# A change to a kernel

A Trainium2 kernel in Tile. Each change is traced through the code before it is run; then its result is given, and at the end why.

## The inputs

From the reference program:

~~~python
D_MODEL = 2048
BATCH = 1
SEQ = 256
DEPTH = 1
A_HEADS = 4
A_DK = 256
A_DV = 512
B_HEADS = 16
B_DK = 128
B_DV = 128
CONV_K = 5
CHUNK = 64
N_BRANCH = 2
D_FF = -(-8 * D_MODEL // (3 * 256)) * 256
EPS = 1e-6
ADA_SCALE = 0.5
A_QK = A_HEADS * A_DK
A_V = A_HEADS * A_DV
B_QKV = 2 * B_HEADS * B_DK + B_HEADS * B_DV
B_V = B_HEADS * B_DV
IN_SIZES = (
    A_QK,
    A_QK,
    A_V,
    A_V,
    2 * A_HEADS,
    2 * A_HEADS,
    B_QKV,
    B_V,
    2 * B_HEADS,
    2 * B_HEADS,
    N_BRANCH * D_MODEL,
)
IN_SPLITS = tuple(int(s) for s in np.cumsum(IN_SIZES)[:-1])
D_IN = int(sum(IN_SIZES))
kernel_name = 'hybrid_mlstm_gdn_bidir_block'
_drawn_inputs = setup_inputs
def setup_inputs(seed: int = 0) -> dict:
    key = jax.random.key(seed)
    ks = jax.random.split(key, 24)
    f32 = jnp.float32
    nrm = lambda k, shape, s: jax.random.normal(k, shape, f32) * s
    gain = lambda k, shape: 1.0 + 0.02 * jax.random.normal(k, shape, f32)
    dt = jnp.exp(jax.random.uniform(ks[10], (DEPTH, 2, B_HEADS), f32, np.log(1e-3), np.log(1e-1)))
    return {
        'x': nrm(ks[0], (BATCH, SEQ, D_MODEL), 1.0),
        'c': nrm(ks[1], (BATCH, D_MODEL), 1.0),
        'ada_w': nrm(ks[2], (DEPTH, D_MODEL, 6 * D_MODEL), ADA_SCALE * D_MODEL ** -0.5),
        'ada_b': nrm(ks[3], (DEPTH, 6 * D_MODEL), 0.02),
        'norm_mix_w': gain(ks[4], (DEPTH, D_MODEL)),
        'w_in': nrm(ks[5], (DEPTH, D_MODEL, D_IN), D_MODEL ** -0.5),
        'mlstm_b_i': nrm(ks[6], (DEPTH, 2, A_HEADS), 0.1),
        'mlstm_b_f': jnp.linspace(3.0, 6.0, A_HEADS, dtype=f32) + nrm(ks[7], (DEPTH, 2, A_HEADS), 0.1),
        'mlstm_norm_w': gain(ks[8], (DEPTH, A_V)),
        'gdn_conv_w': nrm(ks[9], (DEPTH, CONV_K, B_QKV), CONV_K ** -0.5),
        'gdn_A_log': jnp.log(jax.random.uniform(ks[11], (DEPTH, 2, B_HEADS), f32, 1.0, 16.0)),
        'gdn_dt_bias': dt + jnp.log(-jnp.expm1(-dt)),
        'gdn_norm_w': gain(ks[12], (DEPTH, B_V)),
        'w_branch_a': nrm(ks[13], (DEPTH, A_V, D_MODEL), A_V ** -0.5),
        'w_branch_b': nrm(ks[14], (DEPTH, B_V, D_MODEL), B_V ** -0.5),
        'w_out': nrm(ks[15], (DEPTH, D_MODEL, D_MODEL), D_MODEL ** -0.5),
        'norm_ffn_w': gain(ks[16], (DEPTH, D_MODEL)),
        'w_gate_up': nrm(ks[17], (DEPTH, D_MODEL, 2 * D_FF), D_MODEL ** -0.5),
        'w_down': nrm(ks[18], (DEPTH, D_FF, D_MODEL), D_FF ** -0.5),
        'norm_final_w': gain(ks[19], (D_MODEL,)),
    }
def setup_inputs(seed=0):
    import zlib
    import numpy as np
    out = dict(_drawn_inputs(seed))
    spreads = {}
    factors = {'norm_mix_w': 8.0,
     'mlstm_b_i': 8.0,
     'mlstm_norm_w': 8.0,
     'gdn_A_log': 3.093,
     'gdn_norm_w': 8.0,
     'norm_ffn_w': 8.0,
     'norm_final_w': 2.913}
    for name, (base, spread) in spreads.items():
        noise = np.random.default_rng([zlib.crc32(name.encode()), seed]).standard_normal(out[name].shape)
        drawn = base * np.exp(spread * noise) if base else spread * noise
        out[name] = __import__('jax').numpy.asarray(drawn.astype(out[name].dtype))
    for name, factor in factors.items():
        out[name] = (out[name] * factor).astype(out[name].dtype)
    return out
~~~

## The kernel

This version passes the check below. Parts that the changes do not touch are left out, as marked.

~~~python
from contextlib import ExitStack
import numpy as np
import concourse.bass as bass
import concourse.tile as tile
from concourse import mybir
from concourse._compat import with_exitstack
F32 = mybir.dt.float32
F32R = mybir.dt.float32r
AF = mybir.ActivationFunctionType
ALU = mybir.AluOpType
PSUM = bass.MemoryType.PSUM
P = 128
T = 256
D = 2048
KB = D // P
EPS = 1e-6
NH_A, DK_A, DV_A = 4, 256, 512
NH_B, DK_B = 16, 128
# ... lines 19 to 21 left out
GRP = 4
N0 = 4 + 3 * GRP
# ... lines 24 to 33 left out
CS_ID = 128
# ... lines 35 to 42 left out
def hybrid_block(ctx: ExitStack, tc: tile.TileContext, xr, nfr, crow, pk_d, cst_d, ada2, ada4, win0, winb, wint, wba, wbb, wo, wgu, wd, out, dbg=None):
    nc = tc.nc
    V, S, G, PE = nc.vector, nc.scalar, nc.gpsimd, nc.tensor
    def pool(stack, name, bufs=1, **kw):
# ... lines 47 to 49 left out
    rows_p = pool(ctx, "rows")
# ... lines 51 to 55 left out
    def big(p, dt, name):
        return p.tile([P, KB, T], dt, tag="b16", name=name)
    def order(ins, yes=True):
        return tc.keep_in_program_order(ins) if yes else ins
    def gps(name):
        return g_ps.tile([P, 512], F32, tag="g", name=name)
    row_c = crp.tile([P, D + 2], F32, name="crow")
# ... lines 63 to 65 left out
    c1 = st.tile([1, D], F32, tag="raw", bufs=3, name="c1")
    S.dma_start(c1, crow.unsqueeze(0))
    S.dma_start(cst[:, CS_ID : CS_ID + P], cst_d[:, CS_ID : CS_ID + P])
    pkn = cp.tile([P, KB], F32, name="pkn")
    S.dma_start(pkn, pk_d[:, PK_NMIX : PK_NFFN])
    S.dma_start(cst[:, CS_SGN:], cst_d[:, CS_SGN:])
    ident = cst[:, CS_ID : CS_ID + P]
# ... lines 73 to 78 left out
    mods = cp.tile([P, 2, 2, KB], F32R, name="mods")
    epsc = cp.tile([P, 1], F32, name="epsc")
    V.memset(epsc, EPS)
    mod = cp.tile([P, 64], F32, name="mod")
    V.memset(row_c[:, D:], 1.0)
# ... lines 84 to 88 left out
    def ask():
        part, b = unasked.pop(0)
        home = homes.pop(0)
        raw = home.tile([P, D], F32, tag="ada", name=f"ada{part}_{b}")
        order(nc.sync.dma_start(raw, ada4[part - 2, b]))
        asked.append([part, b, raw, home, 0])
    def add():
        part, b, raw, home, _ = asked.pop(0)
        homes.append(home)
        c = (part - 2) * KB + b
        order(V.scalar_tensor_tensor(raw, raw, 1.0, row_c[:, :D], ALU.mult, ALU.mult, accum_out=mod[:, c : c + 1]))
        if b == KB - 1:
            c, o = slice((part - 2) * KB, (part - 1) * KB), PK_ADAB + part * KB
            V.tensor_tensor(mod[:, c], mod[:, c], pk[:, o : o + KB], ALU.add)
    def ada_parts(*parts):
        unasked.extend((part, b) for part in parts for b in range(KB))
    def raw_tile(shape, name):
        return st.tile(shape, F32, tag="raw", bufs=3, name=name)
    behind = []
    def settle(keep=0, only=None):
        now = [f for f in behind if only is None or f.__name__ == only]
        for f in now[: len(now) - keep]:
            behind.remove(f)
# ... lines 112 to 118 stand in the diff
                ask()
            add()
            n -= 1
    def pump():
        count[0] += 1
        for a in asked:
            a[-1] += 1
        if every[0] and count[0] % every[0] == 0:
            owed[0] = 1
        more = bool(unasked and every[0] and homes)
        if asked and owed[0] and asked[0][-1] > 2 and not held[0]:
            owed[0] = 0
            add()
        if more:
            ask()
    def fjob(name, src, done):
        ps = acc_ps.tile([P, 512], F32, tag="acc", name=f"acc_{name}")
        o = ps[:, :T]
        raw = raw_tile([P, KB, P], f"raw_{name}")
        nc.sync.dma_start(raw, src)
        for k0 in range(0, KB, 8):
            wh = st.tile([P, 8, P], F32R, tag="wh", bufs=3, name=f"wh_{name}_{k0}")
# ... lines 141 to 147 stand in the diff
                PE.matmul(o, wh[:, k], woven(hl[:, kk]), start=False, stop=False)
                PE.matmul(o, wl[:, k], woven(hh[:, kk]), start=False, stop=kk == KB - 1)
            pump()
            if k0:
                done(o.rearrange("p (c h) -> p h c", h=2))
            yield True
    def woven(a, n=2):
        return a.rearrange("p (h c) -> p c h", h=n)
    def tjob(name, chunks, xh, xl, done, early=0, by_token=None, steps=1, late=2, lead=None, parts=((0, slice(0, 512)), (1, slice(0, 512)))):
        raws = {}
        def halves(u, k0):
            if u not in raws:
                raws[u] = raw_tile([P, 4, 512], f"raw_{name}_{u}")
                nc.sync.dma_start(raws[u], chunks[u])
            home = lead if lead and not u else st
            wh = home.tile([P, 2, 512], F32R, tag="wh", bufs=2 if home is lead else 3, name=f"wh_{name}_{u}_{k0}")
# ... lines 164 to 170 stand in the diff
        for i, q in enumerate(todo[:early]):
            made.append(halves(*q))
            if steps > 1 or i == early - 1:
                yield True
        ps = [acc_ps.tile([P, 512], F32, tag="acc", name=f"acc_{name}_{t}") for t in range(2)]
        last = 4 * len(chunks) - 1
        if by_token:
            ends, todo = todo[-late:], todo[:-late]
        if lead:
            for t in range(2):
                for k in range(4):
                    hi, lo = (woven(a[:, k % 2]) for a in made[k // 2])
# ... lines 183 to 191 stand in the diff
        for n, (u, k0) in enumerate(todo):
            wh, wl = made.pop(0) if made else halves(u, k0)
            for k in range(2):
                kk = 4 * u + k0 + k
                for t in range(2):
                    c = slice(t * P, (t + 1) * P)
                    order(PE.matmul(ps[t], xh[:, kk, c], woven(wh[:, k]), start=kk == 0, stop=False), early and steps > 1)
                    PE.matmul(ps[t], xl[:, kk, c], woven(wh[:, k]), start=False, stop=False)
                    PE.matmul(ps[t], xh[:, kk, c], woven(wl[:, k]), start=False, stop=kk == last)
            pump()
            if k0:
                if u == len(chunks) - 1:
                    done(ps)
            yield True
            if early and steps > 1:
                if n + early < len(todo):
                    made.append(halves(*todo[n + early]))
                yield True
        if by_token:
            w = [halves(*q) for q in ends]
            by_token()
            for i, (t, part) in enumerate(parts):
# ... lines 214 to 217 left out
                for k in range(2 * late):
                    kk = last + 1 - 2 * late + k
                    wh, wl = (woven(a[:, k % 2])[:, part.start // 2 : part.stop // 2] for a in w[k // 2])
                    PE.matmul(o, xh[:, kk, c], wh, start=i == 2 and not k, stop=False)
                    PE.matmul(o, xl[:, kk, c], wh, start=False, stop=False)
                    PE.matmul(o, xh[:, kk, c], wl, start=False, stop=kk == last)
# ... lines 224 to 226 left out
        for _ in job:
            pass
    fills = []
    def fill(n=1):
        while n and fills:
            if next(fills[0], None):
                n -= 1
            else:
                fills.pop(0)
    def split(hi, lo, v):
        S.activation(hi, v, AF.Copy)
        V.tensor_tensor(lo, v, hi.bitcast(F32), ALU.subtract)
    bT = cp.tile([P, 2, 32], F32, name="bT")
    eT = cp.tile([P, 2, 2, 8], F32, name="eT")
    mT = cp.tile([P, 2, 2, 8], F32, name="mT")
    alpha_d = tc.dram_tile([2, NH_B, T], F32, name="alpha_d")
    mal_d = tc.dram_tile([2, NH_A, T], F32, name="mal_d")
    kq_d = [tc.dram_tile([4, P, T], F32, name=f"kq_d{h}") for h in range(NH_A)]
    v_d = [tc.dram_tile([P, 2, 512], F32, name=f"v_d{h}") for h in range(NH_A)]
    o_d = [tc.dram_tile([P, 2, 512], F32, name=f"o_d{h}") for h in range(NH_A)]
    ma_d = [tc.dram_tile([P, 2, 512], F32, name=f"ma_d{g}") for g in range(4)]
# ... lines 248 to 254 stand in the diff
    fr = pool(sf, "fr", side="right")
    Dm = cst[:, CS_D : CS_D + 384]
    heads, parts = {}, {}
    npad = [0]
    NB = 6
    NP_ = 4
    pads = []
    for i in range(NP_):
        pd = fr.tile([P, T + 4], F32, name=f"pad{i}")
        G.memset(pd, 0.0)
        pads.append(pd)
    als = {}
    def decay_load(h):
        al = als[h] = fr.tile([P, 2, T + 8], F32, tag="al", bufs=2, name=f"al{h}")
        order(G.memset(al[:, :, 0:8], 0.0))
        order(G.dma_start(al[:, :, 8:], alpha_d[:, h].partition_broadcast(P)))
    def gdn_conv(h, j, ps, pin=False):
# ... lines 272 to 282 left out
        if ps is not None:
            S.activation(pd[:, 2 : T + 2].rearrange("p (h c) -> p h c", h=2), ps, AF.Copy)
        settle(1)
        cv = fr.tile([P, T], F32, tag="cv", bufs=2, name=f"cv{h}_{j}")
        S.activation(cv, pd[:, 2 : T + 2], AF.Copy, scale=w[2])
        for i in (0, 1, 3, 4):
            order(V.scalar_tensor_tensor(cv, pd[:, i : i + T], w[i], cv, ALU.mult, ALU.add), pin)
# ... lines 290 to 302 left out
    def keep_f(dst, name):
        def done(ps):
            ev = evp.tile([P, T], F32, tag="evf", bufs=2, name=f"ev_{name}")
            S.activation(ev.rearrange("p (h c) -> p h c", h=2), ps, AF.Copy)
            S.dma_start(dst, ev)
        return done
    def z_job(g, early=0):
# ... lines 310 to 313 left out
        return tjob(f"z{g}", [wint[g, u] for u in range(4)], hh, hl, done, early)
    def b_job(h, j):
        return fjob(f"b{h}_{j}", winb[3 * (h - GRP) + j], lambda ps: gdn_conv(h, j, ps))
    def a_qk(h, j):
        return fjob(f"a{h}_{j}", winb[36 + 4 * h + j], keep_f(kq_d[h][j], f"a{h}_{j}"))
    def a_vo(i, h):
        return tjob(
            f"{'vo'[i]}{h}", [wint[4 + 4 * i + h, u] for u in range(4)], hh, hl,
            keep((v_d, o_d)[i][h], (AF.Copy, AF.Sigmoid)[i], f"{'vo'[i]}{h}"),
# ... lines 323 to 331 left out
    def evict(o):
        if o <= 3 * GRP:
            S.activation(pads[(o - 1) % NP_][:, 2 : T + 2], first[o], AF.Copy)
    def gates(w0, zz, first):
        evict(1)
        order(V.tensor_scalar(zz, first[0], pk[:, PK_GB : PK_GB + 1], sgn, ALU.add, ALU.mult))
# ... lines 338 to 341 left out
        order(S.activation(u, u, AF.Exp, scale=-1.0))
# ... lines 343 to 347 left out
        order(V.tensor_scalar(den, u, 2.0, None, ALU.add))
# ... lines 349 to 351 left out
        G.memset(tr, 0.0)
# ... lines 353 to 362 left out
        for c in (15, 13, 11, 9):
            V.scalar_tensor_tensor(poly, poly, 2.0 / c, s2, ALU.add, ALU.mult)
# ... lines 365 to 367 left out
        for c in (7, 5, 3):
            V.scalar_tensor_tensor(poly, poly, 2.0 / c, s2, ALU.add, ALU.mult)
        V.scalar_tensor_tensor(poly, poly, 2.0, u, ALU.add, ALU.mult)
        sp = w0.tile([P, T], F32, name="sp")
        V.scalar_tensor_tensor(sp, zz, 0.0, poly, ALU.max, ALU.add)
        V.tensor_scalar(sp, sp, ea, -1.0, ALU.mult, ALU.mult)
        def factors():
            order(S.activation(s2[32:64], sp[32:64], AF.Exp))
            G.dma_start(alpha_d.rearrange("d h t -> (d h) t"), s2[32:64])
# ... lines 377 to 382 left out
        G.memset(mm[64:72], 0.0)
        R = slice(64, 72)
        V.tensor_tensor_scan(mm[R, 0, 1:], fi[R], zz[R], 0.0, ALU.add, ALU.max)
        V.tensor_tensor_scan(mm[R, 1, 0:T][:, ::-1], fi[R, ::-1], zz[R, ::-1], 0.0, ALU.add, ALU.max)
        ex = w0.tile([P, 2, 3, T], F32, name="ex")
        for v, (cur, prev) in enumerate(((mm[R, 0, 1:], mm[R, 0, 0:T]), (mm[R, 1, 0:T], mm[R, 1, 1:]))):
            V.tensor_tensor(ex[R, v, 0], fi[R], prev, ALU.add)
            V.tensor_tensor(ex[R, v, 0], ex[R, v, 0], cur, ALU.subtract)
            V.tensor_scalar(ex[R, v, 1], cur, -1.0, None, ALU.mult)
            V.tensor_tensor(ex[R, v, 2], zz[R], cur, ALU.subtract)
            yield
        def weights():
            order(S.activation(ex[R], ex[R], AF.Exp))
            for v in range(2):
                r0 = 64 + 4 * v
                G.dma_start(mal_d[v], ex[r0 : r0 + 4, v, 0])
# ... lines 399 to 403 left out
        ev0 = w0.tile([P, D + 2], F32, tag="ra", bufs=5, name="ev0")
        for j in range(3):
            S.activation(ev0[:, j * T : (j + 1) * T], first[13 + j], AF.Copy)
# ... lines 407 to 409 left out
        ptr = gps("ptr")
        for v in range(2):
            for t in range(2):
                c0 = (v * 2 + t) * P
                PE.transpose(ptr[:, c0 : c0 + P], tr[:, v, t * P : (t + 1) * P], ident)
# ... lines 415 to 420 left out
    with ExitStack() as s0:
        w0 = pool(s0, "w0")
        x = w0.tile([P, KB, T], F32, name="x")
        ss = w0.tile([P, 2], F32, name="ssx")
        rows = w0.tile([P, T], F32, name="rows")
        xt = []
        for t in range(2):
            xt.append(w0.tile([P, D + 2], F32, tag="ra", bufs=5, name=f"xt{t}"))
            order(nc.sync.dma_start(xt[t][:, :D], xr[:, t]))
        junk = hl.rearrange("p b t -> p (b t)")
        c_row(0)
        order(S.activation(junk[:, :D], xt[0][:, :D], AF.Square, accum_out=ss[:, 0:1]))
# ... lines 433 to 435 left out
        order(S.activation(ss, ss, AF.Sqrt, bias=epsc, scale=1.0 / D))
        def spans(b):
            return (slice(0, 1024), slice(1024, D + 2)) if b == KB - 1 else (slice(0, D + 2),)
        def loads(b):
            ra = [w0.tile([P, D + 2], F32, tag="ra", bufs=5, name=f"ra{b}_{i}") for i in range(2)]
            raw = st.tile([P, N0, P], F32, tag="raw", bufs=3, name=f"raw0_{b}")
# ... lines 442 to 444 left out
            n = 4 if b == KB - 1 else N0
            for o in range(0, N0, n):
                order(nc.sync.dma_start(raw[:, o : o + n], win0[b, :, o : o + n]))
            return ra, raw
        def scale(b, ra):
# ... lines 450 to 452 left out
        def summed(b, rows, f, m):
            cs = spans(b)
            for i, c in enumerate(cs):
                order(V.scalar_tensor_tensor(rows[:, c], rows[:, c], f, row_c[:, c], ALU.mult, ALU.mult, accum_out=m[:, i : i + 1]))
            if len(cs) > 1:
                order(V.tensor_tensor(m[:, 0:1], m[:, 0:1], m[:, 1:2], ALU.add))
        def spread(b):
            order(V.tensor_tensor(x[:, b], x[:, b], rows, ALU.mult))
        ra, raw = loads(0)
        m2 = scale(0, ra)
        order(V.reciprocal(ss, ss))
        dg = w0.tile([P, T], F32, name="dgx")
        for t in range(2):
            order(V.tensor_scalar(dg[:, t * P : (t + 1) * P], ident, ss[:, t : t + 1], None, ALU.mult))
        summed(0, ra[1], 1.0, m2[:, 1])
        for b2 in range(KB // 2):
            px = gps(f"pxx{b2}")
            for e in range(2):
                for t in range(2):
                    order(PE.transpose(px[:, e * T + t * P : e * T + (t + 1) * P], xt[t][:, (2 * b2 + e) * P : (2 * b2 + e + 1) * P], ident))
            order(S.activation(x[:, 2 * b2 : 2 * b2 + 2], px.rearrange("p (e t) -> p e t", e=2), AF.Copy))
        prow = acc_ps.tile([P, 512], F32, tag="acc", name="prow")
        order(PE.matmul(prow[:, :T], ones, dg, start=True, stop=True))
        order(S.activation(rows, prow[:, :T], AF.Copy))
        order(S.activation(w0.tile([P, 1], F32, name="warm"), ones1, AF.Exp))
        banks = [acc_ps.tile([P, 512], F32, tag="acc", name=f"first{i}") for i in range(4)]
        banks += [gps(f"first{i}") for i in range(4, 8)]
# ... lines 480 to 483 left out
        for b in range(KB):
            if b:
                ra, raw = loads(b)
                m2 = scale(b, ra)
# ... lines 488 to 491 left out
            order(S.activation(x[:, b], x[:, b], AF.Identity, scale=m2[:, 0, 0:1], bias=m2[:, 1, 0:1]))
            order(S.activation(hh[:, b], x[:, b], AF.Copy))
            if b < KB - 1:
                spread(b + 1)
            for bb in ((b - 1,) if b < KB - 1 else (b - 1, b)):
                if bb >= 0:
                    order(V.tensor_tensor(hl[:, bb], x[:, bb], hh[:, bb].bitcast(F32), ALU.subtract))
            for o in range(N0 if b < KB - 1 else 4):
                PE.matmul(
                    first[o], raw[:, o], x[:, b], start=b == 0 and o % 2 == 0, stop=b == KB - 1 and o % 2 == 1
                )
        wh = [st.tile([P, 8, P], F32R, tag="wh", bufs=3, name=f"wh_first{i}") for i in range(2)]
        wl = [st.tile([P, 8, P], F32R, tag="wl", bufs=3, name=f"wl_first{i}") for i in range(2)]
        for o0 in range(4, N0, 4):
            w = [a[o0 // 8][:, o0 % 8 : o0 % 8 + 4] for a in (wh, wl)]
            order(S.activation(w[0], raw[:, o0 : o0 + 4], AF.Copy))
            order(V.tensor_tensor(w[1], raw[:, o0 : o0 + 4], w[0].bitcast(F32), ALU.subtract))
            for o in range(o0, o0 + 4):
                PE.matmul(first[o], w[0][:, o - o0], hh[:, KB - 1], start=False, stop=False)
                PE.matmul(first[o], w[0][:, o - o0], hl[:, KB - 1], start=False, stop=False)
                PE.matmul(first[o], w[1][:, o - o0], hh[:, KB - 1], start=False, stop=o % 2 == 1)
# ... lines 513 to 515 left out
        next(opened)
        silu = behind.pop()
        zj = z_job(0, 2)
        next(zj)
# ... lines 520 to 522 left out
        for i, _ in enumerate(opened):
            fill(2 if i in (2, 3, 4, 6, 8, 9, 10) else 1)
# ... lines 525 to 532 left out
    for a in ccs + [X, UL]:
        G.memset(a, 0.0)
    uus = {}
    def gdn_phase1(h):
# ... lines 537 to 540 left out
        def decay():
            af, ab = al[:, 0, 8:], al[:, 1, 8:]
            for o, a, m in (
                (dec[:, 0, 0:256], af, Dm[:, 128:384]),
                (dec[:, 0, 256:384], af[:, P:], ident),
                (dec[:, 1, 0:256][:, ::-1], ab[:, ::-1], Dm[:, 0:256][:, ::-1]),
                (dec[:, 1, 256:384][:, ::-1], ab[:, 0:P][:, ::-1], ident[:, ::-1]),
            ):
                order(V.tensor_tensor_scan(o, a, m, 0.0, ALU.mult, ALU.add), not h)
# ... lines 550 to 553 left out
        S.activation(kh, kq, AF.Copy)
        V.tensor_tensor(kl, kq, kh.bitcast(F32), ALU.subtract)
        sq = fr.tile([P, 2, T], F32, tag="sqkq", bufs=1, name=f"sqkq{h}")
        S.activation(sq, kq, AF.Square)
        vps = gps(f"vps{h}")
        for t in range(2):
            PE.transpose(vps[:, t * P : (t + 1) * P], vf[:, t * P : (t + 1) * P], ident)
        for c in range(4):
            PE.matmul(
                vps[:, 256 + c : 257 + c], sq[:, c // 2, (c % 2) * P : (c % 2 + 1) * P], ones1, start=True, stop=True
# ... lines 564 to 571 left out
        S.activation(nn[:, 0:4], vps[:, 256:260], AF.Sqrt, bias=epsc)
# ... lines 573 to 580 left out
        for t in range(2):
            S.activation(vv[:, t], vps[:, t * P : (t + 1) * P], AF.Copy, scale=nn[:, t : t + 1])
# ... lines 583 to 585 left out
        at = bk.tile([P, 2, 384], F32, tag="at", bufs=NB, name=f"at{h}")
        for t in range(2):
            ks = gps(f"ks{h}_{t}")
# ... lines 589 to 599 left out
            if t == 0:
                V.tensor_tensor(gg[:, 0], kk[:, P:], dec[:, 0, P:256], ALU.mult)
                V.tensor_tensor(at[:, 0, 0:256], qk, dec[:, 0, 0:256], ALU.mult)
                V.tensor_tensor(at[:, 1, 256:384], qk[:, 0:P], dec[:, 1, 256:384], ALU.mult)
            else:
                V.tensor_tensor(gg[:, 1], kk[:, 0:P], dec[:, 1, 0:P], ALU.mult)
                V.tensor_tensor(at[:, 0, 256:384], qk[:, P:], dec[:, 0, 256:384], ALU.mult)
                V.tensor_tensor(at[:, 1, 0:256], qk, dec[:, 1, 0:256], ALU.mult)
        V.transpose(mi[:, 2:4].rearrange("p t c -> p (t c)"), mb.rearrange("p t c -> p (t c)"))
        g, hl_ = divmod(h, GRP)
        if g not in uus:
            uus[g] = bk.tile([64, 32, 32], F32, tag="uu", bufs=1, name=f"uu{g}")
        inst = inst_d[g][16 * hl_ : 16 * hl_ + 16]
        for b in range(4):
            order(G.dma_start(
                inst[4 * b : 4 * b + 4].rearrange("x j i -> j x i"), mi[32 * b : 32 * b + 32, :, 32 * b : 32 * b + 32]
            ), b)
# ... lines 617 to 623 stand in the diff
        def corners():
            for b in range(4):
                r0, c0 = 32 * b, 32 * (b ^ 1)
                order(S.activation(cc[r0 : r0 + 32, 0, :, c0 : c0 + 32], (mb if b % 2 else mi)[r0 : r0 + 32, 0:2, c0 : c0 + 32], AF.Copy))
            for b in range(2):
                r0, c0 = 64 * b, 64 * (b ^ 1)
                order(S.activation(cc[r0 : r0 + 64, 1, :, c0 : c0 + 64], (mb if b else mi)[r0 : r0 + 64, 0:2, c0 : c0 + 64], AF.Copy))
        behind.append(corners)
        heads[h] = (cc, gg, at, vv, r4, sg3)
        yield
# ... lines 634 to 644 stand in the diff
            order(V.tensor_tensor(
                t3,
                uu[:, 0:i, i : i + 1].broadcast_to([64, i, w]),
                uu[:, i : i + 1, i + 1 :].broadcast_to([64, i, w]),
                ALU.mult,
            ))
# ... lines 651 to 665 stand in the diff
        def mix(dst, a, ca, b, cb):
            order(V.tensor_scalar(dst, b, cb, None, ALU.mult))
            order(V.scalar_tensor_tensor(dst, a, ca, dst, ALU.mult, ALU.add))
        mix(R[:, 0], Ft, even, Bt, odd)
        mix(R[:, 1], B_, even, F_, odd)
        yield
        for i, ab in enumerate(((Ft, Bt), (B_, F_))):
            for b in range(4):
                r = slice(32 * b, 32 * b + 32)
                order(S.activation(X[r, i, :, b % 2], ab[b // 2][r], AF.Copy))
            yield
        for i, a in enumerate((F_, B_)):
            for b in range(4):
                r = slice(32 * b, 32 * b + 32)
                if i:
                    order(V.tensor_copy(UL[r, i, :, r], a[r]))
                else:
                    order(S.activation(UL[r, i, :, r], a[r], AF.Copy))
            yield
    def gdn_phase2(g, p):
# ... lines 686 to 691 left out
        p1 = gps(f"p1_{g}_{p}")
# ... lines 693 to 701 left out
        p2 = gps(f"p2_{g}_{p}")
# ... lines 703 to 707 left out
        S.activation(X4[32:64, 1, :, hs, 0], m4(E_[32:64]), AF.Copy)
        S.activation(X4[64:96, 1, :, hs, 1], m4(E_[64:96]), AF.Copy)
        S.activation(X4[32:64, 0, :, hs, 0], m4(Et[0:32]), AF.Copy)
        S.activation(X4[64:96, 0, :, hs, 1], m4(Et[96:128]), AF.Copy)
        yield
        p3 = gps(f"p3_{g}_{p}")
# ... lines 714 to 721 left out
        for b in range(4):
            c = 32 * (b ^ 1)
            S.activation(UL4[32 * b : 32 * b + 32, b % 2, :, hs, c : c + 32], m4(E_[32 * b : 32 * b + 32]), AF.Copy)
        yield
        p4 = gps(f"p4_{g}_{p}")
        for i, (t, e) in enumerate(te):
            PE.matmul(p4[:, i * 64 : (i + 1) * 64], pt1[:, i], X[:, 1, 4 * t + 2 * p + e], start=True, stop=True)
        S.activation(UL4[0:64, 0, :, hs, 64:128], m4(p4[0:64, 0 : 2 * P]), AF.Copy)
# ... lines 730 to 734 left out
        def apply(name, rhs, t0, t1):
            ps = pair4(gps(f"{name}_{g}_{p}"))
# ... lines 737 to 739 left out
            for e in range(2):
                sg3 = hd[e][5]
                S.activation(z[:, e, t0], ps[:, e, 0], AF.Copy, scale=sg3[:, t0, 0:1])
                S.activation(z[:, e, 2 + t1], ps[:, e, 1], AF.Copy, scale=sg3[:, t1, 1:2])
        apply("pa", lambda e: hd[e][3], 0, 1)
        yield
        pb = pair4(gps(f"pb_{g}_{p}"))
        for e in range(2):
            for i in range(2):
                PE.matmul(pb[:, e, i], hd[e][1][:, i], z[:, e, 3 * i], start=True, stop=True)
            V.tensor_tensor(r[:, e], hd[e][3][:, ::-1], pb[:, e], ALU.subtract)
# ... lines 751 to 753 left out
        po2 = gps(f"po_{g}_{p}")
        px = gps(f"px_{g}_{p}")
        for e in range(2):
            at, zz_ = hd[e][2], z[:, e]
            po = po2[:, 2 * e * P : 2 * (e + 1) * P]
            PE.matmul(po[:, 0:P], at[:, 0, 0:P], zz_[:, 0], start=True, stop=False)
            PE.matmul(po[:, 0:P], at[:, 1, 256:384], zz_[:, 2], start=False, stop=False)
            PE.matmul(po[:, 0:P], at[:, 1, 0:P], zz_[:, 3], start=False, stop=True)
            PE.matmul(po[:, P : 2 * P], at[:, 0, P:256], zz_[:, 0], start=True, stop=False)
            PE.matmul(po[:, P : 2 * P], at[:, 0, 256:384], zz_[:, 1], start=False, stop=False)
            PE.matmul(po[:, P : 2 * P], at[:, 1, P:256], zz_[:, 3], start=False, stop=True)
# ... lines 765 to 767 left out
        for e, on in enumerate(ons):
            h, hl_ = 4 * g + 2 * p + e, 2 * p + e
            for t in range(2):
                PE.transpose(px[:, (2 * e + t) * P : (2 * e + t + 1) * P], on[:, t], ident)
        for e in range(2):
            h, hl_ = 4 * g + 2 * p + e, 2 * p + e
            obt = obp.tile([P, T], F32, tag="obt", bufs=2, name=f"obt{h}")
            S.activation(obt, px[:, e * T : (e + 1) * T], AF.Copy, scale=pk[:, PK_GNW + h : PK_GNW + h + 1])
            S.dma_start(ob_d[g][hl_], obt)
        yield
    def gdn_norm(g, p, po2, rqs):
# ... lines 779 to 787 left out
        def scaled():
            order(S.activation(so[:, 1], so[:, 1], AF.Sqrt, bias=epsc, scale=1.0 / (DK_B * DK_B)))
# ... lines 790 to 799 left out
    def steps(*gens):
        gens = list(gens)
        while gens:
            gens = [g for g in gens if next(g, "end") != "end"]
            if gens:
                yield
    def drive(gen, n=2):
        for _ in gen:
            fill(n)
    def stream(h0):
        todo = []
        def piece():
            for q in list(todo):
                q[0] -= 1
                if not q[0]:
                    todo.remove(q)
                    next(heads1[q[1]])
        for h in range(h0, min(h0 + 2, NH_B)):
# ... lines 818 to 822 left out
        while todo:
            fill(1)
            piece()
            yield True
        while True:
            fill(1)
            yield True
    mq, sq_ = {}, ExitStack()
    def o_load(g, home):
        o4 = home.tile([P, 4, T], F32, tag="o4", bufs=2 if g else 1, name=f"o4_{g}")
        G.dma_start(o4, ob_d[g].rearrange("h p t -> p h t"))
        return o4
    def mlstm(h):
        mp, load = mq["pool"], G
# ... lines 837 to 844 left out
        order(V.tensor_tensor_scan(dec[:, 0, 0:256], af, Dm[:, 128:384], 0.0, ALU.mult, ALU.add))
        order(V.tensor_tensor_scan(dec[:, 0, 256:384], af[:, P:], ident, 0.0, ALU.mult, ALU.add))
        order(V.tensor_tensor_scan(dec[:, 1, 0:256][:, ::-1], ab[:, ::-1], Dm[:, 0:256][:, ::-1], 0.0, ALU.mult, ALU.add))
        order(V.tensor_tensor_scan(
            dec[:, 1, 256:384][:, ::-1], ab[:, 0:P][:, ::-1], ident[:, ::-1], 0.0, ALU.mult, ALU.add
        ))
        psc = gps(f"psc{h}")
# ... lines 852 to 870 left out
        G.dma_start(so, o_d[h])
# ... lines 872 to 877 left out
        pd_ = gps(f"pden{h}")
# ... lines 879 to 887 left out
        sq = ml.tile([P, DV_A], F32, tag="sqh", bufs=2, name=f"sqh{h}")
        ss = ml.tile([P, 2], F32, tag="ssh", bufs=2, name=f"ssh{h}")
        yield
        for t in range(2):
            pn = []
            for d in range(2):
                ph = gps(f"ph{h}_{t}_{d}")
# ... lines 895 to 898 left out
            order(S.activation(hs[:, t], pn[0], AF.Copy, scale=dn[:, t, 0:1]), h < 2)
            order(V.scalar_tensor_tensor(hs[:, t], pn[1], dn[:, t, 1:2], hs[:, t], ALU.mult, ALU.add), h < 2)
            order(S.activation(sq, hs[:, t], AF.Square, accum_out=ss[:, t : t + 1]), h < 2)
            yield
        S.activation(ss, ss, AF.Sqrt, bias=epsc, scale=1.0 / DV_A)
# ... lines 904 to 907 left out
        for e2 in range(2):
            px = gps(f"pxa{h}_{e2}")
            for e in range(2):
                f = 2 * e2 + e
                for t in range(2):
                    PE.transpose(px[:, e * T + t * P : e * T + (t + 1) * P], hs[:, t, f * P : (f + 1) * P], ident)
                b = 4 * h + f
                c = pk[:, PK_MNW + b : PK_MNW + b + 1]
                pe_ = px[:, e * T : (e + 1) * T]
                S.activation(hah[:, b], pe_, AF.Copy, scale=c)
                V.scalar_tensor_tensor(hal[:, b], pe_, c, hah[:, b].bitcast(F32), ALU.mult, ALU.subtract)
        yield
    heads1 = {h: gdn_phase1(h) for h in range(NH_B)}
    after = (0, 1, 2, 1, 2, 2, 2, 2, 4, 0)
    last = (0, 1, 2, 1, 2, 2, 1, 1, 3, 0)
    second = (0, 2, 2, 1, 2, 2, 2, 2, 3, 0)
    for pair in ((0, 1), (2, 3)):
        for h in pair:
            if h >= 2:
                for j in range(3):
                    gdn_conv(h, j, None)
                fill(2)
        for n, _ in enumerate(steps(*(heads1[h] for h in pair))):
            fill(3 + n)
    ada_parts(2, 3, 4)
    def invert(g):
# ... lines 934 to 948 stand in the diff
        if g == 3:
            settle()
            sf.close()
            mq["pool"] = pool(sq_, "mq", side="right")
            first2 = [mlstm(h) for h in range(2)]
            for c in first2:
                next(c)
            o4s = [o_load(0, mq["pool"])]
# ... lines 957 to 965 stand in the diff
                    next(blocks, None)
# ... lines 967 to 973 stand in the diff
            if g < 3:
                while 4 * g + 2 * p + 5 not in heads:
                    next(pieces)
        if g < 3:
            fills.insert(0, z_job(g + 1))
            every[0] = owed[0] = 0
            invert(g + 1)
    settle()
    sx.close()
    sm_ = ExitStack()
    pool(sc, "edgeC").tile([P, 56], F32, name="edgeC")
    bigC = pool(sc, "bigC", 2)
    gtp = pool(sc, "gtp")
    ml = pool(sm_, "ml")
    obh, obl = big(bigC, F32R, "obh"), big(bigC, F32R, "obl")
    def o_split(g, o4):
        order(S.activation(obh[:, 4 * g : 4 * g + 4], o4, AF.Copy))
        order(V.tensor_tensor(obl[:, 4 * g : 4 * g + 4], o4, obh[:, 4 * g : 4 * g + 4].bitcast(F32), ALU.subtract))
# ... lines 992 to 1002 left out
    def y_a(g):
        gt = gtp.tile([P, 2, 512], F32, tag="gt", bufs=2, name=f"gta{g}")
        nc.sync.dma_start(gt, ma_d[g])
        def done(ps):
            c = slice(g * 512, (g + 1) * 512)
            for t in range(2):
                V.tensor_tensor(gt[:, t], gt[:, t], ps[t], ALU.mult)
                V.tensor_tensor(mg[:, t, c], mg[:, t, c], gt[:, t], ALU.add)
        return tjob(f"ya{g}", [wba[g, u] for u in range(4)], hah, hal, done)
    def merged(g, mgh, mgl):
        for e2 in range(2):
            px = gps(f"pxm{g}_{e2}")
            for e in range(2):
                f = 2 * e2 + e
                for t in range(2):
                    PE.transpose(
                        px[:, e * T + t * P : e * T + (t + 1) * P], mg[:, t, g * 512 + f * P : g * 512 + (f + 1) * P], ident
                    )
            b = 4 * g + 2 * e2
            split(mgh[:, b : b + 2], mgl[:, b : b + 2], px.rearrange("p (e t) -> p e t", e=2))
# ... lines 1023 to 1029 left out
    fill(1)
    next(cores)
    fill(2)
    next(cores)
    for g in range(2):
        o_split(g, o4s[g])
        o4s.append(o_load(g + 2, ml))
        if not g:
            next(cores)
    o_split(2, o4s[2])
    fill(1000)
# ... lines 1041 to 1047 left out
    mg = mgp.tile([P, 2, D], F32, name="mg")
    mq["pool"] = pool(sm_, "mr")
    fills[:] = [y_bs()]
    fill(3)
    o_split(3, o4s[3])
    fill(2)
# ... lines 1054 to 1056 left out
    fill(1000)
# ... lines 1058 to 1063 left out
    gm = sr.tile([P, D], F32, name="gm")
    dgs = {}
    def row_diag(part, g, rp):
        ms = mods[:, part == 5]
        if not g:
            m = mod[:, (part - 2) * KB : (part - 1) * KB]
            V.tensor_copy(ms[:, 0], m)
            V.tensor_tensor(ms[:, 1], m, ms[:, 0].bitcast(F32), ALU.subtract)
        dg = dgs[part, g] = rp.tile([P, 2, 4, P], F32R, tag="dg", bufs=2, name=f"dg{part}_{g}")
        for i in range(2):
            V.tensor_tensor(
                dg[:, i], ident.unsqueeze(1).broadcast_to([P, 4, P]),
                ms[:, i, 4 * g : 4 * g + 4].bitcast(F32).unsqueeze(2).broadcast_to([P, 4, P]), ALU.mult,
            )
    def row_spread(part, g, dst):
        pr = gps(f"row{part}_{g}")
# ... lines 1080 to 1082 left out
        S.activation(woven(dst[:, g * 512 : (g + 1) * 512]), pr.rearrange("p (c h) -> p c h", h=2), AF.Copy)
    for g in range(4):
        for i, _ in enumerate(y_a(g)):
# ... lines 1086 to 1095 left out
    for _ in range(2):
        next(o_first)
# ... lines 1098 to 1102 left out
    x1 = xp.tile([P, 2, D], F32, name="x1")
    S.dma_start(x1, xr)
    def residual(t, g, ps, gate, ss, rp, hold=False, part=slice(0, 512), acc=None, new=slice(0, 512), between=None):
# ... lines 1106 to 1111 left out
        order(V.tensor_tensor(x1[:, t, c], x1[:, t, c], tm[:, part], ALU.add), hold)
        order(S.activation(tm[:, new], x1[:, t, n], AF.Square, accum_out=ss[:, t, g : g + 1] if acc is None else acc), hold)
    def root():
        order(S.activation(rs1[:, 2:3], ones1, AF.Sqrt))
    def means(ss, rs):
        order(V.tensor_reduce(rs[:, 3:5], ss[:, :, 0:3], mybir.AxisListType.X, ALU.add))
        order(V.tensor_scalar(rs[:, 3:5], rs[:, 3:5], 1.0 / D, EPS, ALU.mult, ALU.add))
    def token_root(rs, t, part=None):
        order(S.activation(rs[:, t : t + 1], rs[:, part or 5 + t :][:, :1], AF.Sqrt, bias=rs[:, 3 + t : 4 + t], scale=1.0 / D))
# ... lines 1121 to 1123 left out
    rs1 = xp.tile([P, 8], F32, name="rs1")
    sgs, later, xns, hfs = {}, {}, {}, {}
# ... lines 1126 to 1136 left out
    def gate(j):
        return tjob(f"gt{j}", [wgu[j, 0, u] for u in range(4)], Late("h"), Late("l"), gate_done(j), 0 if j else 2, steps=2, lead=None if j else xq)
    affn = xp.tile([P, KB], F32, name="affn")
    sh = ExitStack()
    hp = pool(sh, "hp", side="right")
    hfh = hp.tile([P, KB, T], F32R, name="hfh")
    hfl = hp.tile([P, KB, T], F32R, name="hfl")
    later.update(pool=hp, h=hfh, l=hfl)
    sl = ExitStack()
    xq = pool(sl, "xq", side="right")
    gt0 = gate(0)
    scaling = {}
    def normed(q, t, parts, eng):
        if q not in xns:
            xns[q] = hp.tile([P, 2, 512], F32, tag="sg", bufs=2, name=f"xn{q}")
        o, i = xns[q][:, t, parts], x1[:, t, q * 512 + parts.start : q * 512 + parts.stop]
        if eng is G:
            G.tensor_scalar(o, i, ss1[:, t, 3:4], None, ALU.mult)
        elif eng is V:
            order(V.tensor_scalar(o, i, rs1[:, t : t + 1], None, ALU.mult))
        else:
# ... lines 1158 to 1178 stand in the diff
    def last_o(t, ps, part):
        sq = rs1[:, 5 + t : 6 + t]
        if not t:
            residual(0, 3, ps, gm, ss1, wp, True, acc=sq)
            token_root(rs1, 0)
        elif part == left:
            def first_tile():
                token_rstd(rs1, 0)
                normed(0, 0, right, V)
                normed(0, 0, left, S)
            residual(1, 3, ps, gm, ss1, wp, True, acc=sq, new=left, between=first_tile)
            share(0)
# ... lines 1191 to 1209 stand in the diff
        means(ss1, rs1)
    def done_o(g, *a):
        if g == 3:
            last_o(*a)
        else:
            for t, ps in enumerate(a[0]):
                residual(t, g, ps, gm, ss1, wp)
    for g in range(4):
        if g == 3:
            root()
        for i, _ in enumerate(o_job(g, front_o if g == 3 else None) if g else o_first, 0 if g else 2):
            if g == 3 and i in (2, 4):
                next(gt0)
            if g == 3 and i == 3:
# ... lines 1224 to 1226 left out
                V.scalar_tensor_tensor(
                    affn, mod[:, 2 * KB : 3 * KB], 1.0, pk[:, PK_NFFN : PK_NFFN + KB], ALU.add, ALU.mult
                )
    if dbg is not None and "x1" in dbg:
        G.dma_start(dbg["x1"], x1)
# ... lines 1232 to 1235 left out
    def block(b):
        px = gps(f"pxn{b}")
        for t in range(2):
            f = b % 4 * P
            order(PE.transpose(px[:, t * P : (t + 1) * P], xns[b // 4][:, t, f : f + P], ident))
        hfs[b] = hp.tile([P, T], F32, tag="hf", bufs=2, name=f"hf{b}")
        f, m = affn[:, b : b + 1], mod[:, KB + b : KB + b + 1]
        def scaled():
            if b % 2 and b > 2:
                order(S.activation(hfs[b], px[:, 0:T], AF.Identity, scale=f, bias=m))
            else:
                order(V.tensor_scalar(hfs[b], px[:, 0:T], f, m, ALU.mult, ALU.add))
        def high():
            if b % 2 and b > 2:
                order(S.activation(hfh[:, b], hfs[b], AF.Copy))
            else:
                order(S.activation(hfh[:, b], px[:, 0:T], AF.Identity, scale=f, bias=m))
        return scaled, high
    def low(b):
        order(V.tensor_tensor(hfl[:, b], hfs.pop(b), hfh[:, b].bitcast(F32), ALU.subtract))
    def pair(b, split):
        (s0, h0), (s1, h1) = block(b), block(b + 1)
        s0()
        split()
        h0()
        s1()
        h1()
        low(b)
        low(b + 1)
# ... lines 1265 to 1273 stand in the diff
    pair(6, lambda: next(gt0))
    for t in range(2):
        normed(2, t, whole, G)
    for b in range(6, KB, 2):
        next(gt0)
        if b + 2 < KB:
            pair(b + 2, lambda: next(gt0))
        else:
            next(gt0)
        if b % 4 == 0 and b < 12:
            for t in range(2):
                normed(b // 4 + 1, t, slice(0, 512), G)
    next(gt0)
    sl.close()
# ... lines 1288 to 1292 left out
    for j in range(FB // 4):
        run(gate(j) if j else gt0)
        sg = sgs.pop(j)
        run(tjob(f"up{j}", [wgu[j, 1, u] for u in range(4)], hfh, hfl,
                 lambda ps: [V.tensor_tensor(sg[:, t], sg[:, t], ps[t], ALU.mult) for t in range(2)]))
        for e2 in range(2):
            px = gps(f"pxf{j}_{e2}")
            for e in range(2):
                f = 2 * e2 + e
                for t in range(2):
                    PE.transpose(px[:, e * T + t * P : e * T + (t + 1) * P], sg[:, t, f * P : (f + 1) * P], ident)
            b = 4 * j + 2 * e2
            split(ffh[:, b : b + 2], ffl[:, b : b + 2], px.rearrange("p (e t) -> p e t", e=2))
    sh.close()
    dp = pool(ctx, "dp", side="right")
    gf = dp.tile([P, D], F32, name="gf")
    nf = dp.tile([P, D], F32, name="nf")
# ... lines 1310 to 1316 left out
    def finish(t):
# ... lines 1318 to 1320 left out
        for g in (2, 0, 3, 1):
# ... lines 1322 to 1326 left out
            else:
                order(S.activation(o, o, AF.Copy, scale=r))
# ... lines 1329 to 1347 left out
def _blocks(w, nb, kb=KB):
# ... lines 1349 to 1357 left out
def _arrays(x, c, ada_w, ada_b, norm_mix_w, w_in, mlstm_b_i, mlstm_b_f, mlstm_norm_w, gdn_conv_w,
# ... lines 1359 to 1385 left out
    for h in range(NH_B):
# ... lines 1387 to 1390 left out
    gate = np.zeros((D, P), np.float32)
# ... lines 1392 to 1398 left out
    adaT = ada_w[0].T.reshape(6, KB, P, D)
    bias = np.zeros((2, KB, P, 2), np.float32)
    bias[:, :, :, 0] = ada_b[0].reshape(6, KB, P)[1::-1]
    bias[0, :, :, 1] = 1.0
    gu = w_gate_up[0].reshape(4, 4, P, 2, KD, 512).transpose(4, 3, 0, 2, 1, 5)
    return {
        "xr": np.ascontiguousarray(x[0].reshape(2, P, D).transpose(1, 0, 2)),
# ... lines 1406 to 1409 left out
        "ada2": np.ascontiguousarray(np.concatenate([adaT[1::-1], bias], 3).transpose(1, 2, 0, 3)),
# ... lines 1411 to 1420 left out
def kernel(**inputs):
# ... lines 1422 to 1428 left out
    args.append(nc.dram_tensor("outT", (P, 2, D), F32, kind="ExternalOutput").ap())
# ... lines 1430 to 1433 left out
    return np.ascontiguousarray(o.transpose(1, 0, 2).reshape(T, D))[None]
~~~

## The check

Each version is built for the chip and then run in the instruction-level simulator with its race detector on. The run must end, and the outputs must be finite and agree with the reference within bounds. A version can fail by a data race, a semaphore race, a deadlock, NaN or inf, wrong values, a read of memory that it has not written, or a refusal by the build. The simulator fills memory that was never written with NaN and refuses most reads of bytes that still belong to an earlier tile. Tile gives a tile its slot at its first write; tiles of one tag take their slots in the order in which the code first writes them, while other ready work may be reordered; a deadlock over slots is found when the kernel is built.

## Change 1, to the kernel above

~~~diff
--- before.py
+++ after.py
@@ -112,7 +112,6 @@
             f()
     count, every = [0], [0]
     owed, held = [0], [False]
-    beside = [False]
     def sums(n=1):
         while n and (unasked or asked):
             if not asked:
@@ -141,7 +140,7 @@
             wl = st.tile([P, 8, P], F32R, tag="wl", bufs=3, name=f"wl_{name}_{k0}")
             S.activation(wh, raw[:, k0 : k0 + 8], AF.Copy)
             settle()
-            order(V.tensor_tensor(wl, raw[:, k0 : k0 + 8], wh.bitcast(F32), ALU.subtract), beside[0])
+            V.tensor_tensor(wl, raw[:, k0 : k0 + 8], wh.bitcast(F32), ALU.subtract)
             for k in range(8):
                 kk = k0 + k
                 PE.matmul(o, wh[:, k], woven(hh[:, kk]), start=kk == 0, stop=False)
@@ -164,7 +163,7 @@
             wl = home.tile([P, 2, 512], F32R, tag="wl", bufs=2 if home is lead else 3, name=f"wl_{name}_{u}_{k0}")
             order(S.activation(wh, raws[u][:, k0 : k0 + 2], AF.Copy), early)
             settle()
-            order(V.tensor_tensor(wl, raws[u][:, k0 : k0 + 2], wh.bitcast(F32), ALU.subtract), early or beside[0])
+            order(V.tensor_tensor(wl, raws[u][:, k0 : k0 + 2], wh.bitcast(F32), ALU.subtract), early)
             return wh, wl
         todo = [(u, k0) for u in range(len(chunks)) for k0 in (0, 2)]
         made = []
@@ -183,9 +182,9 @@
                     c = slice(t * P, (t + 1) * P)
                     for a, w in ((xh, hi), (xh, lo), (xl, hi)):
                         order(PE.matmul(ps[t], a[:, k, c], w, start=not k and w is hi and a is xh, stop=False))
-                    if k % 2:
+                    if k % 2 or k > t + 1:
                         yield True
-                        if t:
+                        if k % 2 and t:
                             made.append(halves(*todo[k // 2 + 2]))
                             yield True
             todo, made = todo[2:], made[2:]
@@ -248,7 +247,7 @@
     mb_d = [tc.dram_tile([P, 2, 512], F32, name=f"mb_d{g}") for g in range(4)]
     ob_d = [tc.dram_tile([4, P, T], F32, name=f"ob_d{g}") for g in range(4)]
     inst_d = [tc.dram_tile([64, 32, 32], F32, name=f"inst_d{g}") for g in range(NH_B // GRP)]
-    inv_d = [tc.dram_tile([64, 32, 32], F32, name=f"inv_d{g}") for g in range(NH_B // GRP)]
+    inv_d = [tc.dram_tile([32, 4, 16, 32], F32, name=f"inv_d{g}") for g in range(NH_B // GRP)]
     hh = big(bigA, F32R, "hh")
     hl = big(bigA, F32R, "hl")
     evp = pool(sa, "evp", side="right")
@@ -617,7 +616,7 @@
         final = hl_ == GRP - 1
         if h + 2 < NH_B and not final:
             decay_load(h + 2)
-        order(G.dma_start(uus[g][hl_::GRP], inst))
+        order(G.dma_start(uus[g][16 * hl_ : 16 * hl_ + 16], inst))
         if h + 2 < NH_B and final:
             decay_load(h + 2)
         cc = ccs[h % NB]
@@ -634,11 +633,13 @@
     def gdn_invert(g):
         uu = uus.pop(g)
         tmp = bk.tile([64, 256], F32, tag="utmp", bufs=1, name=f"utmp{g}")
+        inv = inv_d[g].rearrange("j b (x h) i -> h (b x) j i", h=GRP)
         def store(rows):
-            G.dma_start(inv_d[g][:, rows], uu[:, rows])
+            for e in range(GRP):
+                G.dma_start(inv[e, :, rows], uu[16 * e : 16 * e + 16, rows])
         yield
         order(V.memset(uu.rearrange("p j i -> p (j i)")[:, ::33], 1.0))
-        size, each, chunk = 0, *((200, 765) if g else (125, 580))
+        size = 0
         for i in range(30, 0, -1):
             w = 31 - i
             t3 = tmp[:, 0 : i * w].rearrange("p (j c) -> p j c", j=i)
@@ -651,15 +652,15 @@
             order(V.tensor_tensor(uu[:, 0:i, i + 1 :], uu[:, 0:i, i + 1 :], t3, ALU.add))
             if i == 16:
                 store(slice(16, 32))
-            size += i * w + each
-            if size > chunk:
-                size = size - chunk if g else 0
+            size += i * w + 125
+            if size > 580:
+                size = 0
                 yield
         store(slice(0, 16))
     def gdn_blocks(g):
         cg = bk.tile([P, 2, 512], F32, tag="uu", bufs=1, name=f"cg{g}")
         for b in range(4):
-            G.dma_start(cg[32 * b : 32 * b + 32, 0], inv_d[g][16 * b : 16 * b + 16].rearrange("x j i -> j x i"))
+            G.dma_start(cg[32 * b : 32 * b + 32, 0], inv_d[g][:, b].rearrange("j x i -> j (x i)"))
         yield
         order(V.transpose(cg[:, 1], cg[:, 0]))
         F_, Bt, Ft, B_ = (cg[:, i // 2, (i % 2) * 256 : (i % 2 + 1) * 256].rearrange("p (m c) -> p m c", m=8) for i in range(4))
@@ -934,15 +935,13 @@
         gen = gdn_invert(g)
         next(gen)
         fill(4 if g else 6)
-        beside[0] = g > 0
         for _ in gen:
             fill(1)
-        beside[0] = False
     invert(0)
     for g in range(4):
         blocks = gdn_blocks(g)
         next(blocks)
-        fill(5 if g else 8)
+        fill(7 if g else 8)
         next(blocks)
         fill(1)
         pairs = [gdn_phase2(g, p) for p in range(2)]
@@ -957,9 +956,6 @@
         every[0] = 1
         for p in range(2):
             pieces = stream(4 * g + 2 * p + 4)
-            ahead = not g and p
-            if ahead:
-                next(pieces)
             for n in range(1, 10):
                 held[0] = n < 4
                 if p == 0:
@@ -967,7 +963,7 @@
                 next(pairs[p], None)
                 if g == 3 and n == (8, 4)[p]:
                     next(first2[p])
-                for _ in range(last[n] if g == 3 else second[n] - (ahead and n == 8) if p else after[n]):
+                for _ in range(last[n] if g == 3 else second[n] if p else after[n]):
                     next(pieces)
             for _ in pairs[p]:
                 pass
@@ -1158,21 +1154,23 @@
             order(S.activation(o, i, AF.Copy, scale=rs1[:, t : t + 1]))
     left, right, whole = slice(0, 256), slice(256, 512), slice(0, 512)
     def turned(t):
-        px = gps(f"pxn_{t}")
+        px = [gps(f"pxn_{t}_{i}") for i in range(2)]
+        at = [px[b // 3][:, b % 3 * P : (b % 3 + 1) * P] for b in range(4)]
         for b in range(4):
-            order(PE.transpose(px[:, b * P : (b + 1) * P], xns[0][:, t, b * P : (b + 1) * P], ident))
-        scaling[t] = px, xq.tile([P, 4, P], F32, tag="hf4", bufs=1, name=f"hf4_{t}")
-    def factors_of(b):
-        return affn[:, b : b + 1], mod[:, KB + b : KB + b + 1]
+            order(PE.transpose(at[b], xns[0][:, t, b * P : (b + 1) * P], ident))
+        scaling[t] = at, xq.tile([P, 4, P], F32, tag="hf4", bufs=1, name=f"hf4_{t}")
+    def block1(t, b):
+        f, m = affn[:, b : b + 1], mod[:, 3 * KB + b : 3 * KB + b + 1]
+        at, hf = scaling[t]
+        if b == 3:
+            order(S.activation(hf[:, b], at[b], AF.Identity, scale=f, bias=m))
+        else:
+            order(V.tensor_scalar(hf[:, b], at[b], f, m, ALU.mult, ALU.add))
     def high1(t, b):
-        f, m = factors_of(b)
-        order(S.activation(hfh[:, b, t * P : (t + 1) * P], scaling[t][0][:, b * P : (b + 1) * P], AF.Identity, scale=f, bias=m))
+        order(S.activation(hfh[:, b, t * P : (t + 1) * P], scaling[t][1][:, b], AF.Copy))
     def low1(t, b):
-        f, m = factors_of(b)
-        px, hf = scaling[t]
         c = slice(t * P, (t + 1) * P)
-        order(V.tensor_scalar(hf[:, b], px[:, b * P : (b + 1) * P], f, m, ALU.mult, ALU.add))
-        order(V.tensor_tensor(hfl[:, b, c], hf[:, b], hfh[:, b, c].bitcast(F32), ALU.subtract))
+        order(V.tensor_tensor(hfl[:, b, c], scaling[t][1][:, b], hfh[:, b, c].bitcast(F32), ALU.subtract))
     def share(t):
         order(S.activation(ss1[:, t, 3:4], rs1[:, t : t + 1], AF.Copy))
         normed(1, t, whole, G)
@@ -1191,19 +1189,23 @@
         else:
             turned(0)
             def first_block():
+                order(V.scalar_tensor_tensor(rs1[:, 4:5], sq, 1.0 / D, rs1[:, 4:5], ALU.mult, ALU.add))
+                block1(0, 0)
                 high1(0, 0)
-                low1(0, 0)
-                order(V.scalar_tensor_tensor(rs1[:, 4:5], sq, 1.0 / D, rs1[:, 4:5], ALU.mult, ALU.add))
-                high1(0, 1)
-                high1(0, 2)
             residual(1, 3, ps, gm, ss1, wp, True, part, rs1[:, 7:8], part, first_block)
+            low1(0, 0)
             token_root(rs1, 1, 7)
-            high1(0, 3)
-            low1(0, 1)
-            low1(0, 2)
+            block1(0, 1)
+            high1(0, 1)
+            block1(0, 2)
             token_rstd(rs1, 1)
             normed(0, 1, right, V)
             normed(0, 1, left, S)
+            low1(0, 1)
+            high1(0, 2)
+            block1(0, 3)
+            high1(0, 3)
+            low1(0, 2)
             share(1)
             low1(0, 3)
     def front_o():
@@ -1265,9 +1267,13 @@
     next(gt0)
     next(gt0)
     turned(1)
+    next(gt0)
     for b in range(4):
+        block1(1, b)
         high1(1, b)
-        low1(1, b)
+        if b:
+            low1(1, b - 1)
+    low1(1, 3)
     next(gt0)
     pair(4, lambda: next(gt0))
     next(gt0)
~~~

### Trace

1. The diff, in order.
   - `beside` is dropped. Its only uses are the flag of `order` on two `wl` subtractions in `fjob` and `halves`, plus the two settings in `invert`.
   - The `lead` part of `tjob` yields at `k % 2 or k > t + 1`. `halves` is still called only at odd `k` with `t` = 1.
   - `inv_d` becomes `[32, 4, 16, 32]`. `uus` rows become `16 * hl_ ...` and are no longer strided by 4. `store` issues four DMAs, and `gdn_blocks` reads `inv_d[g][:, b]`.
   - `gdn_invert` yields by one fixed size rule. `fill(5)` becomes `fill(7)`, and `ahead` goes.
   - `turned` takes two PSUM tiles (tag `g`). New `block1` writes `hf4`, `high1` copies it, and `low1` subtracts from it. The calls in `last_o` and in the tile 1 loop are reordered, and one `next(gt0)` is added.

2. `beside`: does losing the program-order hold drop a data dependency? The subtraction reads `raw` and `wh` and writes `wl`. All three are tiles, whose semaphores Tile generates from accesses. The `order` call only constrains scheduling. Nothing is left reading the deleted name, because both settings in `invert` and both uses go with it. Closed.

3. The yields in `lead`. For t=0, k=0 gives none and k=1, 2, 3 give one each, so three. For t=1, k=1 gives two, k=2 fails `2 > 2`, and k=3 gives two, so four. The total is seven against six before, and one `next(gt0)` is added after `turned(1)`. The question is whether a t=1 matmul is now traced before its operands are written. The three advances around `turned(1)` match the three t=0 yields, and the t=1 matmuls then follow the `for b` loop. The exact earlier count crosses left-out lines. On the printed ones, the extra yield and the extra advance balance. `made` receives `todo[2]` at k=1 and `todo[3]` at k=3, as before.

4. The inverse layout. Head e of a group fills `inst_d` rows 16e to 16e+15, with row 16e+4b+x. `uus[g][16e:16e+16]` now receives these at partitions 16e+4b+x. Before, partition e+4(4b+x) = 16b+4x+e held the same matrix. Inversion treats each partition alone, so the order does not matter there.
   For the store, `"j b (x h) i -> h (b x) j i"` with h=4 gives x=4. In elements, b steps 512 and x steps 128, and 4·128 = 512, so `(b x)` merges into 16 steps of 128. `inv[e, :, rows]` is 16 × rows × 32, and `uu[16*e:16*e+16, rows]` has the same shape. Matrix (e,b,x) lands at `[j, b, 4x+e, i]`.
   The read `inv_d[g][:, b]` viewed `j (x i)` is 32 × 512 with column block 4x+e. The old read had row 16b+4x+e, whose block is also 4x+e. The values agree.

5. Is all of `inv_d` written before it is read? `store(slice(16, 32))` runs at i=16 and `store(slice(0, 16))` at the end, each for e=0..3, so all j, b and blocks are covered. Columns and rows 16 to 31 of `uu` are final at i=16, since later trips write `uu[:, 0:i, i+1:]` with i ≤ 15, rows 0 to 14. DRAM tiles are tracked by Tile, so the loads wait for the stores. DMA partition ranges starting at 16e move 16 partitions each, which is legal.

6. Yield counts. The first trip has i=30, w=1: size 30+125 = 155. A middle trip, i=15, adds 15·16+125 = 365. The last, i=1, adds 30+125 = 155. The counter only paces `fill(1)`, which stops when `fills` is empty. Dropping `ahead` removes one advance of `pieces` and restores one at n=8. The `while` loop on `heads` still drives phase 1 for g<3. Likely no data order is broken by this.

7. `turned`. b=0..2 go to columns 0, 128 and 256 of `px[0]`, and b=3 to `px[1]`, column 0. Both tiles are fully written where read. `block1` uses VectorE for b<3 and ScalarE for b=3, and the second sits in its own tile. Both write fp32 to SBUF, which is legal.
   `hf4` has one buffer. For tile 0, each `low1(0, b)` follows `block1(0, b)`: `low1(0,0)` after `first_block`, 1 after `block1(0,1)`, 2 after `block1(0,2)`, 3 last. `hf4_1` is first written in `block1(1, 0)`, after every tile 0 reader has been traced. No cycle appears.

8. The statistics. `first_block` still updates `rs1[:, 4:5]` with `sq` inside `residual`, before `token_root(rs1, 1, 7)` reads `rs[:, 4:5]` as bias and column 7 as input. `token_rstd(rs1, 1)` follows, then `normed(0, 1, ...)`. Tile 1's `xns` is ready before `turned(1)`.

9. The operands of `block1`. The removed helper returned `mod[:, KB + b : KB + b + 1]`. The new line is `f, m = affn[:, b : b + 1], mod[:, 3 * KB + b : 3 * KB + b + 1]`. Do both name the same quantity? `add` stores at `c = (part - 2) * KB + b`, so columns 0–15 are part 2, 16–31 part 3, 32–47 part 4 and 48–63 part 5. For b=0 the old read was column 16 and the new is column 48; for b=3, column 19 against 51.

10. What part 5 is. `affn` takes `mod[:, 2 * KB : 3 * KB]`, so part 4 is the FFN scale. The unchanged `block(b)` adds `mod[:, KB + b : KB + b + 1]`, so part 3 is the shift. `row_diag` sets up part 5 as a row beside the part 2 gate. So blocks 0 to 3 of both token tiles get the part 5 value as shift, while blocks 4 to 15 keep part 3. The index is in bounds, since `mod` is `[P, 64]`.

11. Size of the error. With `ADA_SCALE` 0.5 and a weight scale of `D_MODEL ** -0.5`, each part has a spread of a few tenths. The two are independent draws, so the shift of 512 of 2048 FFN input features moves by a few tenths, against normalised features near 8. This is a percent-level change of the FFN input, far above what a high/low split of operands is meant to preserve. When part 5 is summed is on left-out lines. The printed call is `ada_parts(2, 3, 4)`. If it were summed later, these columns would be NaN at this read.

12. Weighing. The layout, the yields and the PSUM split all close. The wrong column in `block1` is met on every schedule, because it is an index and not an ordering. It is expected to finish with finite outputs that differ from the reference; NaN from columns not yet written is the second possibility.

Verdict before the run: it gives wrong values (chance of passing: 3 in 100).

### Result

The version read memory that it had not written, or went out of bounds.

~~~text
RuntimeError: Attempt to read data for sbuf tensor mod_93 (id: 15) accessed memory that's uninitialized
~~~

## Trying a fix

Steps 9 and 10 found this fault, and step 11 named the unwritten case. The message's `mod_93` is the tile `mod`, read in `block1` at `3 * KB + b`, the columns of part 5. The repair has to read part 3's columns, `KB + b`, as `block(b)` does.

~~~diff
--- before.py
+++ after.py
@@ -1161,5 +1161,5 @@
         scaling[t] = at, xq.tile([P, 4, P], F32, tag="hf4", bufs=1, name=f"hf4_{t}")
     def block1(t, b):
-        f, m = affn[:, b : b + 1], mod[:, 3 * KB + b : 3 * KB + b + 1]
+        f, m = affn[:, b : b + 1], mod[:, KB + b : KB + b + 1]
         at, hf = scaling[t]
         if b == 3:
~~~

Columns 16 to 19 of `mod` hold part 3, which `ada_parts(2, 3, 4)` queues and which the passing kernel read at the same place, so the shift is written and is the right one. The patch adds no tile and no instruction. What remains is a second fault that the stop hid: the extra PSUM tile of tag `g` in `turned`, or the count of `next(gt0)` over left-out lines. The trace found those sound on the printed lines. Chance of passing: 88 in 100.

The patched version passed the check.

The run confirms that the shifted column was the fault met here; the patched version was not run on a chip. The patch cures it: `block1` now takes the part 3 shift that `block(b)` takes. It adds no order and gives up no part of the change, and no printed line shows another place to mend. The yields and the extra PSUM tile passed only together with the rest.

## Why change 1 failed

The check states the rule: a read of memory that a version has not written can be a failure of its own, and here it came before any value was compared. Before the change, `factors_of` kept these reads inside what `ada_parts(2, 3, 4)` fills, columns 0 to 47. That part 5 is summed only later is likely, its lines being left out. A chip would likely add whatever bytes lay in those columns to the FFN input of blocks 0 to 3, giving wrong values (not run).

The trace in hindsight. Steps 9 and 10 reached the wrong column and its meaning. Step 11 sized the error from `ADA_SCALE` as though part 5 were already in `mod`, and took the unwritten case only as a NaN. Step 12 then ranked finite wrong values first and NaN second. The printed `ada_parts(2, 3, 4)` and the `[P, 64]` tile without a printed memset pointed to an unwritten read, which the check names as a failure of its own.

Step 11's share of the features holds: 4 blocks of 128 are 512 of 2048. Step 3 said that its earlier count crosses left-out lines, so step 12 went too far in calling the yields closed. The patched version leaves those yields unchanged and passes, so no fault lay there in this check.

The conclusions of steps 4 and 5 on `inv_d` also stand in the patched version. Step 5's reason is too wide, though: columns 16 to 31 are not final at i=16, since the trip i=15 still writes `uu[:, 0:15, 16:]`. Rows 16 to 31 are final, and those are the rows that `store(slice(16, 32))` sends.

To carry over. When a change shifts an index into a tile that is filled in parts, check not only what the new columns mean but which write has filled them by the time of the read; in this check an unfilled part can fail as an unwritten read before any value is compared.
